# A change to a kernel

A Trainium2 kernel in raw Bass. Each change is traced through the code before it is run; then its result is given, and at the end why.

## The inputs

From the reference program:

~~~python
D_MODEL = 1024
BATCH = 1
SEQ = 256
DEPTH = 1
HEAD_DIM = 64
BRANCH_WIDTH = D_MODEL // 2
N_BRANCH = 3
CONV_WIDTH = BRANCH_WIDTH
CONV_K = 3
FOX_HEADS = BRANCH_WIDTH // HEAD_DIM
SWA_HEADS = BRANCH_WIDTH // HEAD_DIM
SWA_KV_HEADS = 2
SWA_GROUP = SWA_HEADS // SWA_KV_HEADS
WINDOW = 128
BLOCK = 128
N_BUCKETS = 32
MAX_DISTANCE = WINDOW
MEM_LEN = 256
X_HEADS = 4
X_HEAD_DIM = D_MODEL // X_HEADS
_FF_RAW = -(-8 * D_MODEL // 3)
D_FF = -(-_FF_RAW // 256) * 256
IN_COLS = (3 * CONV_WIDTH + 3 * FOX_HEADS * HEAD_DIM + FOX_HEADS
           + (SWA_HEADS + 2 * SWA_KV_HEADS) * HEAD_DIM + N_BRANCH * D_MODEL)
RMS_EPS = 1e-6
NEG_INF = -1e30
HG_HEADS = 8
HG_KEY_DIM = 128
HG_VAL_DIM = D_MODEL // HG_HEADS
HG_KEY = HG_HEADS * HG_KEY_DIM
HG_VAL = HG_HEADS * HG_VAL_DIM
HG_CHUNK = 64
SG_GROUPS = 8
SG_GROUP_DIM = 64
SG_WIDTH = SG_GROUPS * SG_GROUP_DIM
SG_CHUNK = 128
FFN_HIDDEN = ((8 * D_MODEL // 3 + 255) // 256) * 256
PLE_DIM = 256
EPS = 1e-6
def setup_inputs(seed=0):
    out = dict(first_inputs(seed))
    for name, value in second_inputs(seed + 1).items():
        if name != "x":
            out[name + "_2"] = value
    return out
def setup_inputs(seed=0):
    import zlib
    import numpy as np
    out = dict(_drawn_inputs(seed))
    spreads = {}
    factors = {'sink': 7.578,
     'xattn_norm_g': 4.187,
     'mem_norm_g': 2.726,
     'hg_norm_2': 2.713,
     'sg_ln_g_2': 2.677,
     'sg_ln_b_2': 5.68}
    for name, (base, spread) in spreads.items():
        noise = np.random.default_rng([zlib.crc32(name.encode()), seed]).standard_normal(out[name].shape)
        drawn = base * np.exp(spread * noise) if base else spread * noise
        out[name] = jnp.asarray(drawn.astype(out[name].dtype))
    for name, factor in factors.items():
        out[name] = (out[name] * factor).astype(out[name].dtype)
    return out
~~~

## The kernel

This version passes the check below. Parts that the changes do not touch are left out, as marked.

~~~python
import numpy as np
import concourse.bass as bass
from concourse import mybir
F32 = mybir.dt.float32
F32R = mybir.dt.float32r
U8 = mybir.dt.uint8
ALU = mybir.AluOpType
ACT = mybir.ActivationFunctionType
X_AXIS = mybir.AxisListType.X
P = 128
T = 256
EPS = 1e-6
# ... lines 13 to 27 left out
def constants():
    i = np.arange(P)
    ident = np.eye(P, dtype=np.float32)
# ... lines 31 to 47 left out
class Signal:
    def __init__(self, nc, name):
        self.sem, self.n, self.at = nc.alloc_semaphore(name), 0, {}
        self.counted = False
    def up(self, what):
        self.n += 1
        assert self.at.get(what, self.n) == self.n, what
        self.at[what] = self.n
        return self.sem, 1
    def on(self, what):
        return self.sem, self.at[what] if self.counted else 1
# ... lines 59 to 61 left out
    def then_inc(self, *_):
        return self
# ... lines 64 to 68 left out
def build(nc, d, out):
    def at(name, shape, dt, kb):
        return nc.alloc_sbuf_tensor_at(name, shape, dt, offset=BASE + int(kb * KB))
    def pair(name, nk, kb):
        two = at(name, [P, 2, nk, T], F32R, kb)
        return two[:, 0], two[:, 1], two
# ... lines 75 to 79 left out
    HA = pair("ha", 8, 72)
    GC = at("gc", [P, P], F32, 88)
    ident = at("ident", [P, P], F32, 88.5)
    ones = at("ones", [P, P], F32, 89)
    M3 = at("m3", [P, 384], F32, 89.5)
    masks = at("masks", [P, 5, 32], U8, 91)
    Rw = at("rw", [P, T], F32, 92)
    Rm = at("rm", [P, T], F32, 93)
    sc = at("sc", [P, 256], F32, 94.5)
    zero = sc[:, 0:1]
    epsc = sc[:, 1:2]
    eps4 = sc[:, 2:3]
    X = at("xres", [P, 8, T], F32, 96)
# ... lines 93 to 101 stand in the diff
    fq = [at(f"fq{u}", [P, 4, T], F32, 164 + 4 * u) for u in range(2)]
    fk = [at(f"fk{u}", [P, 4, T], F32, 172 + 4 * u) for u in range(2)]
    skf = at("skf", [P, 2, P], F32, 180)
    rr = at("rr", [P, T], F32, 180)
    fv = [at(f"fv{u}", [P, 2, 4, P], F32, 184 + 4 * u) for u in range(2)]
# ... lines 107 to 119 left out
    PT2 = [at(f"pt{i}", [P, 768], F32, kb) for i, kb in enumerate((140.5, 203))]
    PT = [PT2[i // 2][:, 384 * (i % 2):384 * (i % 2) + 384] for i in range(4)]
    small = at("small", [32, 768], F32, 120)
    bt = at("bt", [8, 384], F32, 124)
    mg = at("mg", [P, 2, 1024], F32, 184)
    mt = at("mt", [P, 2, 512], F32, 192)
# ... lines 126 to 134 stand in the diff
    prod = [at(f"prod{i}", [P, 2, T], F32, 156 + 2 * i) for i in range(4)]
    v = at("v", [P, 2, 1024], F32, 104)
    q = at("q", [P, 4, T], F32, 112)
# ... lines 138 to 177 left out
    relb = sc[0:32, 32:40]
    sinkc = sc[:, 8:16]
    fb = sc[:, 16:17]
    lbc = sc[:, 100:116]
    lbm = sc[:, 116:132]
    omb = sc[:, 132:148]
    gg = sc[:, 160:168]
# ... lines 185 to 190 stand in the diff
    scratch = nc.dram_tensor("rel_rows", [8, 16, 384], F32)
    scr = scratch.ap()
    x_kept = nc.dram_tensor("x_columns", [P, 8 * T], F32).ap().rearrange("p (k t) -> p k t", k=8)
    def split_sums(s):
        two = banks[s][:, :].rearrange("p (m u t) -> p m u t", u=2, t=T)
        return two[:, :, 0, :], two[:, :, 1, :]
# ... lines 197 to 201 left out
    def wide(ap):
        return ap.rearrange("p (m t) -> p m t", t=T)
    def tokens(s):
        return banks[s][:, :].rearrange("p (t n) -> p t n", t=2)
# ... lines 206 to 211 left out
    s_id, s_m, s_x = sem("ld_ident"), [sem("ld_mem0"), sem("ld_mem1")], [sem(f"ld_x{i}") for i in range(3)]
# ... lines 213 to 222 left out
    pe_turn, pe_sum, pe_score, pe_val = (signal(f"pe_{n}") for n in ("turn", "sum", "score", "value"))
    hi_done, a_split, a_evac, a_stat, a_soft, a_mix = (signal(f"act_{n}") for n in (
        "hi", "split", "evac", "stat", "soft", "mix"))
    p_pad = signal("pool_pad")
    lo_done, v_split, v_evac, v_stat, v_soft, v_mix = (signal(f"dve_{n}") for n in (
        "lo", "split", "evac", "stat", "soft", "mix"))
    units, U, loaded, fills, ring = [], {}, [], [0] * RAW, []
# ... lines 230 to 238 left out
    def cols(w, c0, n, nk_total, step=None):
        step = step or UNIT // n
        view = w.rearrange("(k p) n -> p k n", p=P)
        got = []
        for k0 in range(0, nk_total, step):
            nk = min(step, nk_total - k0)
            got.append((unit_of([(rows_in(nk), view[:, k0:k0 + nk, c0:c0 + n])], nk, n), k0, nk))
        return got
# ... lines 247 to 253 left out
    def flat(name):
        return d[name].rearrange("a k n -> (a k) n")
    w_in, w_kv = flat("w_in"), flat("w_xkv")
# ... lines 257 to 275 left out
    for i in range(6):
        U[f"gate{i}"] = cols(w_in, 3848 + 512 * i, 512, 8)
        if i == 0:
            U["cb"] = cols(w_in, 0, 512, 8)
    GATE_BANK = (1, 1, 0, 1, 0, 1)
    wb = d["w_branch"].rearrange("a b k n -> (a b) k n")
    for g in range(2):
        U[f"br{g}0"], U[f"br{g}1"] = cols(wb[0], 512 * g, 512, 4), cols(wb[1], 512 * g, 512, 4)
        wv = wb[2].rearrange("(u j p) n -> u p j n", u=2, j=4)
        parts = [((lambda r, u=u: r[64 * u:64 * u + 64, :].rearrange("p (k n) -> p k n", k=4)),
# ... lines 286 to 293 stand in the diff
        for i in range(PIECES):
            U[f"{b}g{i}"], U[f"{b}u{i}"] = (cols(flat(w), 256 * i, 256, 8) for w in (gate, up))
        for i in range(4):
            U[f"{b}d{i}"] = cols(flat(down), 256 * i, 256, 22)
# ... lines 298 to 333 left out
    def whole(name):
        return unit_done.on(("unit", U[name][-1][0]))
# ... lines 336 to 346 left out
    def sync(e):
# ... lines 348 to 355 left out
        def fetch_for(*names):
            for name in names:
                for u, _, _ in U[name]:
                    fetch(u + 2 + RAW)
# ... lines 360 to 384 left out
        for i, (u, _, _) in enumerate(U["fq"]):
            fetch(u + 2 + RAW)
            if i < 2:
                h = slice(512 * i, 512 * i + 512)
                e.dma_start(m_tm[:, :, h], m_v[:, :, h]).then_inc(s_m[i], 16)
# ... lines 390 to 396 left out
        e.dma_start(mk[:, :, :], d["c_masks"].rearrange("p (l n) -> p l n", l=5)).then_inc(s_mk, 16)
        fetch_for("cu", "gate0", "cb")
        for i in range(1, 6):
            fetch_for(f"gate{i}")
        e.wait_ge(*v_split.on("conv"))
        e.dma_start(X[:, :, :], x_kept).then_inc(s_x2, 16)
        for g in range(2):
# ... lines 404 to 410 stand in the diff
            e.wait_ge(*v_split.on(("ox", 3)))
            e.dma_start(ws[:, :, :], d["sg_w_2"].rearrange("a g t s -> t (a g) s")).then_inc(s_ws, 16)
            sgb = d["sg_b_2"].rearrange("a g t -> (a g) t").rearrange("(m u) t -> u m t", u=2)
# ... lines 414 to 439 left out
        for end, (t_, a, b) in enumerate(ENDS):
# ... lines 441 to 446 left out
    def tensor(e):
# ... lines 448 to 454 left out
        def unit(name, i, H, s, ready=None, free=None, K=8, nm=4, width=P, off=0):
            n, k0, nk = U[name][i]
            wh, wl = weights(n)
            hi_x, lo_x = H[0], H[1]
# ... lines 459 to 466 left out
            for at_, (m, kk) in enumerate(tiles):
# ... lines 468 to 471 left out
                for j, (a, b) in enumerate(((wh, hi_x), (wh, lo_x), (wl, hi_x))):
                    mm = e.matmul(ps[0:width, m * T:(m + 1) * T], a[:, kk, m * width:(m + 1) * width], b[:, off + k, :],
                                  start=k == 0 and j == 0 and m % 2 == 0, stop=k == K - 1 and j == 2,
                                  skip_group_check=True)
# ... lines 476 to 479 left out
        def piece(name, H, s, ready=None, free=None, K=8, last=False, middle=None, direct=(), early=None):
            last_wait = None
            for n, k0, nk in U[name]:
# ... lines 483 to 489 left out
                for m, kk in tiles:
# ... lines 491 to 503 left out
                    else:
                        e.matmul(banks[s][:, at_:at_ + 512], wh[:, kk, c], H[2][:, :, k, :], start=k == 0, stop=False,
                                 skip_group_check=True)
# ... lines 507 to 511 left out
        def unit_in_two(name, H, s, free):
# ... lines 513 to 516 left out
            for kk in range(nk):
                for m in range(4):
                    at_, c = banks[s][:, m * T:(m + 1) * T], slice(m * P, (m + 1) * P)
                    for j in range(2):
                        e.matmul(at_, wh[:, kk, c], H[j][:, kk, :], start=kk == 0 and j == 0 and m % 2 == 0, stop=False,
                                 skip_group_check=True)
# ... lines 523 to 528 left out
        def linear(name, H, s, ready=None, free=None, between=None, K=8, **kw):
            for i in range(len(U[name])):
                unit(name, i, H, s, ready, free if i == 0 else None, K, **kw)
                if between is not None:
                    between(i)
# ... lines 534 to 539 left out
        def unit_tm(name, i, H, s, free=None, ncol=512, K=8, off=0):
            n, k0, nk = U[name][i]
            wh, wl = weights(n)
            if free is not None:
                e.wait_ge(*free)
            arrived(n)
            for t in range(2):
                for kk in range(nk):
                    k = k0 + kk
                    for j, (a, b) in enumerate(((wh, H[0]), (wh, H[1]), (wl, H[0]))):
                        mm = e.matmul(banks[s][:, t * 512:t * 512 + ncol], b[:, off + k, t * P:(t + 1) * P],
                                      a[:, kk, 0:ncol], start=k == 0 and j == 0, stop=k == K - 1 and j == 2,
                                      skip_group_check=True)
            mm.then_inc(*unit_done.up(("unit", n)))
        def turn(name, src, s, g, free, ks=range(4)):
            if free is not None:
                e.wait_ge(*free)
            for k in ks:
                for t_ in range(2):
                    mm = e.transpose(banks[s][:, k * T + t_ * P:k * T + t_ * P + P],
                                     src[:, t_, (4 * g + k) * P:(4 * g + k + 1) * P], ident[:, :])
                if k % 2:
                    mm.then_inc(*pe_turn.up((name, g, k // 2)))
        def rows_of(name, s, free):
            e.wait_ge(*free)
            for t_ in range(2):
                e.wait_ge(*v_stat.on(("diag", name, t_)))
                mm = e.matmul(banks[s][:, t_ * P:(t_ + 1) * P], ones[:, :], n_tm[:, 0, t_ * P:(t_ + 1) * P],
                              start=t_ == 0, stop=True, skip_group_check=True)
            mm.then_inc(*pe_sum.up(f"rows {name}"))
        def column_sums(name, buf, s, free, ready):
            e.wait_ge(*free)
            e.wait_ge(*ready)
            e.matmul(banks[s][:, 0:T], ones[:, :], buf[:, 0, :], start=True, stop=True).then_inc(
                *pe_sum.up(("sums", name)))
# ... lines 575 to 602 left out
        def sums_and_ple(name, s, i, ps, ready, ple_free):
            n, _, _ = U[f"ple{i}"][0]
            wh, wl = weights(n)
            def part(q):
                t_, c = q // 2, slice(T * (q % 2), T * (q % 2) + T)
                for k in range(2):
                    for j, (a, b) in enumerate(((wh, PL[0]), (wh, PL[1]), (wl, PL[0]))):
                        mm = e.matmul(banks[ps][:, q * T:(q + 1) * T], b[:, k, t_ * P:(t_ + 1) * P], a[:, k, c],
                                      start=k == 0 and j == 0 and q % 2 == 0, stop=k == 1 and j == 2,
                                      skip_group_check=True)
# ... lines 613 to 639 left out
        for j, (a, b) in enumerate(((wh, HA[0]), (wh, HA[1]), (wl, HA[0]))):
# ... lines 641 to 644 left out
            for k in range(2):
                if j == 0 and k == 1:
                    e.wait_ge(s_x[1], 16)
                    turn("x", x_tm, 1, 0, None, (2, 3))
                    e.wait_ge(*a_split.on(("x", 0)))
                if j == 0:
                    e.wait_ge(*(a_split.on("first half") if k == 0 else hi_done.on(n)))
# ... lines 652 to 654 left out
        mm.then_inc(*unit_done.up(("unit", n)))
# ... lines 656 to 660 left out
        e.matmul(banks[3][0:8, 0:384], relb, small[:, 0:384], start=True, stop=True).then_inc(*pe_sum.up("rel"))
        unit("fq", 2, HA, 0, x_ready)
        rows_of("x", 3, v_stat.on("bt"))
        unit("fq", 3, HA, 0, x_ready)
        e.wait_ge(s_g, 16 * 11)
        e.wait_ge(*v_stat.on("gains a"))
        e.transpose(banks[3][:, 512:512 + G_N], g_tm[0:G_N, :], ident[0:G_N, 0:G_N]).then_inc(*pe_turn.up("gains b"))
# ... lines 668 to 680 stand in the diff
            if i == 0:
                e.wait_ge(*v_evac.on("fk"))
            arrived(n)
            for t_ in range(2):
                for kk in range(nk):
                    k = k0 + kk
                    for j, (a, b) in enumerate(((wh, HA[0]), (wh, HA[1]), (wl, HA[0]))):
                        mm = e.matmul(banks[1][:, 512 * t_:512 * t_ + 272], b[:, k, t_ * P:(t_ + 1) * P], a[:, kk, :],
                                      start=k == 0 and j == 0, stop=k == 7 and j == 2, skip_group_check=True)
            mm.then_inc(*unit_done.up(("unit", n)))
        def scores(p):
            if p == 0:
                e.wait_ge(*p_pad.on("heads"))
                e.wait_ge(*v_evac.on("fk"))
                e.wait_ge(*a_evac.on(("fv", 1)))
                e.wait_ge(*v_stat.on("key sums"))
                e.wait_ge(*a_stat.on("query sums"))
# ... lines 698 to 700 left out
            if p >= 1:
                e.wait_ge(*v_soft.on(("max", 2 * p - 1)))
# ... lines 703 to 710 left out
            for c, q_, n in ((0, slice(0, P), P), (P, slice(P, T), T)):
                for u in range(2):
                    qq, kk_ = sides[u]
                    mm = e.matmul(Sb[u][:, c:c + n], qq[:, q_], kk_[:, 0:n], start=c == 0, stop=True,
                                  skip_group_check=True)
# ... lines 716 to 723 stand in the diff
                e.wait_ge(*v_split.on(("y", p // 2 - 1)))
            for i in (2 * p, 2 * p + 1):
                e.wait_ge(*v_soft.on(("p", i)))
                for j in range(3):
                    c = (3 * (i % 2) + j) * P
                    mm = e.transpose(banks[3][:, c:c + P], Lb[i % 3][:, j * P:(j + 1) * P], ident[:, :])
                mm.then_inc(*pe_turn.up(("attn", i)))
        def values(j):
            e.wait_ge(*a_soft.on(("pt", 4 * j + 3)))
            if j == 2:
                e.wait_ge(*a_evac.on("sv"))
            if j >= 1:
                e.wait_ge(*v_split.on(("y", j - 1)))
# ... lines 737 to 746 left out
        def attention(t):
            if t in VALUES_AT:
                values(VALUES_AT.index(t))
            if t % 2 == 0 and 4 <= t <= 18:
                probs(t // 2 - 2)
# ... lines 752 to 758 stand in the diff
            mm = e.transpose(banks[3][:, 768 + t_ * P:768 + (t_ + 1) * P], skf[:, t_, :], ident[:, :])
        mm.then_inc(*pe_turn.up("sk"))
        unit("sq", 1, HA, 0)
        linear("cc", HA, 1, None, a_evac.on("sv"), lambda i: attention(2 + i))
        linear("cu", HA, 0, None, v_evac.on("sq"), lambda i: attention(4 + i))
# ... lines 764 to 771 left out
        e.wait_ge(*v_split.on("conv"))
        e.wait_ge(*a_soft.on(("pt", 15)))
        unit_tm("br00", 0, Y, 2, v_soft.on(("max", 15)), K=4)
        e.wait_ge(*v_split.on(("y", 1)))
        unit_tm("br01", 0, Y, 0, a_stat.on(("gate", 4)), K=4, off=4)
        e.wait_ge(*v_split.on(("y", 3)))
# ... lines 778 to 783 left out
        def turn_merged(at_):
            if at_ == 0:
                e.wait_ge(*v_stat.on(("merged", 1)))
                turn("mg", mg, 3, 1, v_evac.on("br11"))
        both(("mo0", "mo1"), MG, (0, 1), lambda k: v_split.on(("mg", k // 4)),
             (v_evac.on("br10"), v_split.on(("mg", 0))), turn_merged)
        def h_ready(name):
# ... lines 791 to 853 stand in the diff
            def norm_sums():
                column_sums(name, nsq, sums_bank, sums_free, v_stat.on(("fold", name)))
# ... lines 856 to 912 left out
        def mix_values(i):
# ... lines 914 to 919 left out
            for j in range(2):
                for m in (2 * j, 2 * j + 1):
                    c0, vv = (m % 2) * T, [v[:, w, (4 * i + m) * P:(4 * i + m + 1) * P] for w in range(2)]
                    e.matmul(B_[j][:, c0:c0 + T], vv[0], Am[:, 2 * m, :], start=m % 2 == 0, stop=False,
                             skip_group_check=True)
                    e.matmul(B_[j][:, c0 + P:c0 + T], vv[1], Am[:, 2 * m + 1, 0:P], start=False, stop=True,
                             skip_group_check=True)
                    mm = e.matmul(B_[j][:, c0:c0 + P], vv[1], Am[:, 2 * m + 1, P:T], start=False, stop=True,
                                  skip_group_check=True)
# ... lines 929 to 1018 left out
        def gate_unit(name, i, places, ready=None, free=None, by_place=False, last_free=None):
# ... lines 1020 to 1044 left out
            mm.then_inc(*unit_done.up(("unit", n)))
# ... lines 1046 to 1049 left out
        for i in range(2):
            e.wait_ge(*(a_stat.on(("ln", "post ffn")) if i == 0 else a_evac.on(("pp", 1))))
            for t_ in range(2):
                for k in range(4):
                    mm = e.transpose(banks[(1, 3)[i]][:, 512 * t_ + k * P:512 * t_ + (k + 1) * P],
                                     X[:, 4 * i + k, t_ * P:(t_ + 1) * P], ident[:, :])
            mm.then_inc(*pe_turn.up(("out", i)))
# ... lines 1057 to 1062 stand in the diff
        h = LEVEL[n]
        if h == 128:
            return a_mix.on(("am", i, n, w))
# ... lines 1066 to 1068 left out
    def scalar(e):
        def hi(n):
            if n >= len(units):
                return
            r, h, _ = slots(n)
            e.wait_ge(*loaded[n])
            if n not in ring:
                e.wait_ge(*(v_stat.on(("merged2", 1, 1)) if n == U["ple0"][0][0] else v_split.on(("prod b", PIECES - 1))))
            elif ring.index(n) >= SPLIT:
                e.wait_ge(*unit_done.on(("unit", ring[ring.index(n) - SPLIT])))
            e.activation(h, r, ACT.Copy).then_inc(*hi_done.up(n))
# ... lines 1080 to 1088 left out
        def hi_for(*names):
            for name in names:
                for u, _, _ in U[name]:
                    hi(u + 2)
# ... lines 1093 to 1103 left out
        def rs_tm(name, src, col):
            for t_ in range(2):
                e.activation(n_tm[:, t_, :], src[:, t_, :], ACT.Square,
                             accum_out=sc[:, col + t_:col + t_ + 1]).then_inc(*a_stat.up(("square", name, t_)))
            e.wait_ge(*a_stat.on(("square", name, 1)))
            e.activation(sc[:, col:col + 2], sc[:, col:col + 2], ACT.Ln, bias=epsc,
                         scale=1.0 / 1024).then_inc(*a_stat.up(("ln", name)))
            e.wait_ge(*a_stat.on(("ln", name)))
            e.activation(sc[:, col:col + 2], sc[:, col:col + 2], ACT.Exp, bias=zero,
                         scale=-0.5).then_inc(*a_stat.up(("rs", name)))
        def evac_tm(name, s, dst, col=None):
            e.wait_ge(*whole(name))
            for t_ in range(2):
                e.activation(dst(t_), banks[s][:, t_ * 512:t_ * 512 + 512], ACT.Copy,
                             scale=1.0 if col is None else sc[:, col + t_:col + t_ + 1]).then_inc(*a_evac.up((name, t_)))
# ... lines 1119 to 1127 left out
        def inverse_root(name, R, src, ready, scale=1.0 / 1024, bias=epsc):
            e.wait_ge(*ready)
            e.activation(R, src, ACT.Ln, bias=bias, scale=scale).then_inc(*a_stat.up(("ln", name)))
            e.wait_ge(*a_stat.on(("ln", name)))
            e.activation(R, R, ACT.Exp, bias=zero, scale=-0.5).then_inc(*a_stat.up(("r", name)))
# ... lines 1133 to 1143 left out
        e.activation(h[:, 0:512], r[:, 0:512], ACT.Copy).then_inc(*a_split.up("first half"))
        e.activation(HA[0][:, 1, :], banks[1][:, T:2 * T], ACT.Copy, scale=g_col("mix_norm_g", 1)).then_inc(
            *a_split.up(("x", 0)))
        e.activation(h[:, 512:1024], r[:, 512:1024], ACT.Copy).then_inc(*hi_done.up(0))
# ... lines 1148 to 1154 left out
        for g in range(2):
            e.wait_ge(*v_split.on(("x", 2 * g + 1)))
            e.activation(X[:, 4 * g:4 * g + 4, :], banks[1 + g][:, :], ACT.Copy).then_inc(*a_evac.up(("x", g)))
# ... lines 1158 to 1160 left out
        hi(5)
        e.wait_ge(*v_stat.on("lb zero"))
        e.activation(lbm, lbm, ACT.Exp, bias=zero).then_inc(*a_stat.up("lb"))
# ... lines 1164 to 1171 stand in the diff
            v_t = banks[2][:, t_ * 512:t_ * 512 + 512].rearrange("p (m u c) -> p m u c", u=2, c=64)
            for u in range(2):
                mm = e.activation(fv[u][:, t_, :, OWN[u]], v_t[:, :, u, :], ACT.Copy, scale=sc[:, 22 + t_:23 + t_])
# ... lines 1175 to 1182 stand in the diff
        for t_ in range(2):
            r_t = sc[:, 22 + t_:23 + t_]
            e.activation(skt[:, t_, :], banks[1][:, 512 * t_ + P:512 * t_ + T], ACT.Copy, scale=r_t)
            for u in range(2):
                by_parity = banks[1][:, 512 * t_ + T:512 * t_ + T + 16].rearrange("p (w m u) -> p u w m", w=2, u=2)[:, u]
                e.activation(skf[:, t_, OTHER[u]].rearrange("p (w c) -> p w c", w=2)[:, :, 0:4], by_parity, ACT.Copy,
# ... lines 1189 to 1192 left out
        mm.then_inc(*a_evac.up("sv"))
# ... lines 1194 to 1200 left out
        def softmax(i):
            kind, h = heads[i]
            L, mx = Lb[i % 3], sc[:, 64 + 8 * (i % 3):72 + 8 * (i % 3)]
# ... lines 1204 to 1207 left out
            e.activation(L[:, P:3 * P], L[:, P:3 * P], ACT.Exp, bias=mx[:, 1:2],
                         accum_out=mx[:, 3:4]).then_inc(*a_soft.up(("exp", i)))
# ... lines 1210 to 1250 left out
        for i in range(1, 6):
            for k, (u, _, _) in enumerate(U[f"gate{i}"]):
# ... lines 1253 to 1255 left out
                if i == 2 and k == 0:
                    e.wait_ge(*v_stat.on("conv"))
                    e.activation(YH[:, 0:4, :], cc[:, :, :], ACT.Copy).then_inc(*a_split.up("conv"))
                attention(t)
                t += 1
        for g in range(2):
# ... lines 1262 to 1269 left out
            e.wait_ge(*pe_turn.on(("mg", g, 1)))
            e.activation(MG[0][:, 4 * g:4 * g + 4, :], wide(banks[(1, 3)[g]][:, :]), ACT.Copy, scale=0.5).then_inc(
                *a_split.up(("mg", g)))
        def add_into(name, gain):
            for g in range(4):
                e.wait_ge(*v_evac.on((name, g)))
# ... lines 1276 to 1308 stand in the diff
        x_probs(0)
        x_softmax(2)
# ... lines 1311 to 1323 stand in the diff
        ox_hi(3)
        hi(U["xo1"][0][0] + 2)
        hi(U["xo0"][1][0] + 2)
        hi(U["xo1"][1][0] + 2)
        add_into("xo", lambda c: g_col("ffn_norm_g", c))
        def ple(i, s):
            e.wait_ge(*whole(f"ple{i}"))
            e.activation(pp[:, :, 512 * i:512 * i + 512], by_rows(s), ACT.Copy, scale=0.5).then_inc(*a_evac.up(("pp", i)))
        def ffn(b, name, ready, sums_bank, ss):
            def prod_hi(i):
                e.wait_ge(*v_stat.on((f"prod {b}", i)))
                e.activation(PR[0][:, 2 * i:2 * i + 2, :], prod[i % 4][:, :, :],
                             ACT.Copy).then_inc(*a_split.up((f"prod {b}", i)))
# ... lines 1337 to 1392 left out
        def mix_scores(i, n):
# ... lines 1394 to 1406 left out
            elif h == 128:
                for w in range(2):
                    dst = Am[:, :, P:T].rearrange("p (m w) t -> p m w t", w=2)[:, :, w, :]
# ... lines 1410 to 1431 left out
        def half_sigmoids(i, j):
            k_, g_ = ((kf, Pf), (kb, Pb))[j]
# ... lines 1434 to 1495 left out
        for t_ in range(2):
# ... lines 1497 to 1640 left out
        for end, (t_, a, b) in enumerate(ENDS):
# ... lines 1642 to 1647 left out
    def vector(e):
        def lo(n):
            if n >= len(units):
                return
            r, h, l = slots(n)
            e.wait_ge(*hi_done.on(n))
            e.tensor_tensor(l, r, h.bitcast(F32), ALU.subtract).then_inc(*lo_done.up(n))
        def lo_for(*names):
            for name in names:
                for u, _, _ in U[name]:
                    lo(u + 2)
# ... lines 1659 to 1664 left out
        def norm_lo(name, H_, gname, s, g, js=(0, 1)):
            for j in js:
                scaled_lo(name, H_, 2 * g + j, lambda k: banks[s][:, (2 * j + k) * T:(2 * j + k + 1) * T],
                          lambda c: g_col(gname, c))
        def split_lo(what, hi, lo_, src, scale=1.0):
            e.wait_ge(*a_split.on(what))
            if scale == 1.0:
                e.tensor_tensor(lo_, src, hi.bitcast(F32), ALU.subtract).then_inc(*v_split.up(what))
            else:
                e.scalar_tensor_tensor(out=lo_, in0=src, scalar=scale, in1=hi.bitcast(F32), op0=ALU.mult,
                                       op1=ALU.subtract).then_inc(*v_split.up(what))
        def diagonal(name, col):
            e.wait_ge(*a_stat.on(("rs", name)))
            for t_ in range(2):
                e.tensor_scalar(n_tm[:, 0, t_ * P:(t_ + 1) * P], ident[:, :], sc[:, col + t_:col + t_ + 1], None,
                                ALU.mult).then_inc(*v_stat.up(("diag", name, t_)))
        def rows_of(name, R, s):
            e.wait_ge(*pe_sum.on(f"rows {name}"))
            e.tensor_copy(R[:, :], banks[s][:, 0:T]).then_inc(*v_stat.up(("rows", name)))
        def evac(name, s, dst, R, scale=None, mark=True):
            e.wait_ge(*whole(name))
            if scale is None:
                mm = e.tensor_tensor(dst, wide(banks[s][:, :]), rows4(R), ALU.mult)
            else:
                mm = e.scalar_tensor_tensor(out=dst, in0=wide(banks[s][:, :]), scalar=scale, in1=rows4(R), op0=ALU.mult,
                                            op1=ALU.mult)
            mm.then_inc(*v_evac.up(name))
# ... lines 1692 to 1698 left out
        def fold(name, buf):
            e.wait_ge(*a_stat.on(("sq", name, 3)))
            e.tensor_tensor(buf[:, 0:4, :], buf[:, 0:4, :], buf[:, 4:8, :], ALU.add).then_inc(*v_stat.up(("fold4", name)))
            e.wait_ge(*v_stat.on(("fold4", name)))
            e.tensor_tensor(buf[:, 0:2, :], buf[:, 0:2, :], buf[:, 2:4, :], ALU.add).then_inc(*v_stat.up(("fold2", name)))
            e.wait_ge(*v_stat.on(("fold2", name)))
            e.tensor_tensor(buf[:, 0, :], buf[:, 0, :], buf[:, 1, :], ALU.add).then_inc(*v_stat.up(("fold", name)))
# ... lines 1706 to 1711 left out
        e.tensor_copy(GC[:, 0:16], banks[3][:, 512:528]).then_inc(*v_stat.up("gains a"))
# ... lines 1713 to 1718 left out
        e.wait_ge(*pe_sum.on("rel"))
        e.tensor_tensor(bt[:, :], banks[3][0:8, 0:384], small[0:8, 384:768], ALU.add).then_inc(*v_stat.up("bt"))
        diagonal("x", 22)
        e.tensor_scalar(sc[:, 24:26], sc[:, 22:24], 0.5, None, ALU.mult).then_inc(*v_stat.up("half r"))
# ... lines 1723 to 1726 left out
        e.wait_ge(*v_stat.on(("rows", "x")))
        evac_heads("fq", 0, fq, 0.125)
        e.wait_ge(*pe_turn.on("gains b"))
        e.tensor_copy(GC[:, 16:G_N], banks[3][:, 528:512 + G_N]).then_inc(*v_stat.up("gains b"))
        e.wait_ge(*v_stat.on("gains b"))
# ... lines 1732 to 1738 stand in the diff
        e.wait_ge(*v_stat.on("lb 1"))
        e.tensor_tensor(lbm, lbm, lbc, ALU.mult).then_inc(*v_stat.up("lb 2"))
        e.wait_ge(*v_stat.on("lb 2"))
        e.tensor_tensor(lbc, lbm, lbm, ALU.subtract).then_inc(*v_stat.up("lb 3"))
# ... lines 1743 to 1751 stand in the diff
        e.tensor_scalar(cA[0][:, :], banks[3][:, 768:1024], fb, None, ALU.add).then_inc(*v_stat.up("f logit"))
# ... lines 1753 to 1759 stand in the diff
            *v_stat.up("cumulated"))
        def row_max(i):
            kind, h = heads[i]
            w, b = kind == "fox", i % 2
            S, L, mx = Sb[b], Lb[i % 3], sc[:, 64 + 8 * (i % 3):72 + 8 * (i % 3)]
# ... lines 1765 to 1775 left out
            e.tensor_tensor_reduce(L[:, P:3 * P], S[:, P:3 * P], m1, 1.0, -3e38, ALU.add, ALU.max,
                                   mx[:, 1:2]).then_inc(*v_soft.up(("raw max", i)))
            e.wait_ge(*v_soft.on(("raw max", i)))
# ... lines 1779 to 1783 left out
        def normalize(i):
            L, mx = Lb[i % 3], sc[:, 64 + 8 * (i % 3):72 + 8 * (i % 3)]
# ... lines 1786 to 1796 left out
        def attention(t, meanwhile=None):
            pair = (t - 2, t - 1) if t % 2 == 0 and 2 <= t <= 16 else ()
# ... lines 1799 to 1865 left out
        for g in range(2):
            for i in range(3):
# ... lines 1868 to 1872 left out
                dst = merged(g) if i == 0 else mt[:, :, :]
                e.scalar_tensor_tensor(out=dst, in0=gates[:, 2 * i + g], scalar=1.0, in1=tokens(s), op0=ALU.add,
                                       op1=ALU.mult).then_inc(*v_evac.up(name))
                if i:
                    e.wait_ge(*v_evac.on(name))
                    e.tensor_tensor(merged(g), merged(g), mt[:, :, :],
                                    ALU.add).then_inc(*v_stat.up(("merged", g) if i == 2 else ("merging", g)))
# ... lines 1880 to 1886 left out
        def add_half(name, linear, s, i, gain, between=None):
            for j in range(2):
                r = X[:, 4 * i + 2 * j:4 * i + 2 * j + 2, :]
                e.wait_ge(*half(linear, j))
                e.tensor_tensor(r, wide(banks[s][:, 512 * j:512 * j + 512]), r, ALU.add).then_inc(
# ... lines 1892 to 1894 left out
            for g in (2 * i, 2 * i + 1):
                e.wait_ge(*v_evac.on((name, g)))
# ... lines 1897 to 1923 stand in the diff
            e.reciprocal(mx[:, 6:8], mx[:, 2:4]).then_inc(*v_soft.up(("xinverse", h)))
            e.wait_ge(*v_soft.on(("xinverse", h)))
            for t_ in range(2):
                mm = e.tensor_scalar(L[:, t_, :], L[:, t_, :], mx[:, 6 + t_:7 + t_], None, ALU.mult)
# ... lines 1928 to 1949 stand in the diff
        lo(U["xo1"][0][0] + 2)
        lo(U["xo0"][1][0] + 2)
        add_half("xo", "xo0", 1, 0, lambda c: g_col("ffn_norm_g", c), U["xo1"][1][0] + 2)
        add_half("xo", "xo1", 0, 1, lambda c: g_col("ffn_norm_g", c))
        def ffn(b, name, ss):
            def prod_lo(i):
                split_lo((f"prod {b}", i), PR[0][:, 2 * i:2 * i + 2, :], PR[1][:, 2 * i:2 * i + 2, :], prod[i % 4][:, :, :])
            for i in range(PIECES):
# ... lines 1958 to 1967 left out
                e.wait_ge(*a_evac.on(f"{b}g{i}"))
# ... lines 1969 to 2026 left out
        def half_gate(i, j):
            k_, g_, l_, x_ = ((kf, Pf, Qt[0], Xf), (kb, Pb, Qt[1], Xb))[j]
# ... lines 2029 to 2145 left out
        for t_ in range(2):
# ... lines 2147 to 2157 left out
        for t_ in range(2):
# ... lines 2159 to 2323 left out
        for end, (t_, a, b) in enumerate(ENDS):
# ... lines 2325 to 2382 left out
~~~

## The check

Each version is built for the chip and then run in the instruction-level simulator with its race detector on. The run must end, and the outputs must be finite and agree with the reference within bounds. A version can fail by a data race, a semaphore race, a deadlock, NaN or inf, wrong values, a read of memory that it has not written, or a refusal by the build. The simulator fills memory that was never written with NaN and refuses most reads of bytes that still belong to an earlier tile.

## Change 1, to the kernel above

~~~diff
--- before.py
+++ after.py
@@ -93,9 +93,10 @@
     x_tm = at("x_tm", [P, 2, 1024], F32, 96)
     m_tm = at("m_tm", [P, 2, 1024], F32, 104)
     n_tm = at("n_tm", [P, 2, 1024], F32, 112)
-    MN = (at("mn_hi", [P, 8, T], F32R, 144), at("mn_lo", [P, 8, T], F32R, 152))
-    xK = at("xk", [P, 8, T], F32, 120)
-    xV = at("xv", [P, 2, 1024], F32, 128)
+    MN = pair("mn", 8, 144)
+    xK = (at("xk_hi", [P, 8, T], F32R, 120), at("xk_lo", [P, 8, T], F32R, 172))
+    xV = (at("xv_hi", [P, 2, 1024], F32R, 128), at("xv_lo", [P, 2, 1024], F32R, 136))
+    join = [at(f"join{i}", [P, 2, T], F32, 200 + 2 * i) for i in range(2)]
     mk = at("mk", [P, 5, 32], F32, 160)
     g_tm = at("g_tm", [P, P], F32, 181)
     gates = at("gates", [P, 6, 2, 512], F32, 160)
@@ -126,9 +127,10 @@
     MG = (at("mg_hi", [P, 8, T], F32R, 128), at("mg_lo", [P, 8, T], F32R, 136))
     nsq = at("nsq", [P, 8, T], F32, 164)
     nh = at("nh", [P, 8, T], F32, 174)
-    xq = at("xq", [P, 8, T], F32, 184)
+    xq = (at("xq_hi", [P, 8, T], F32R, 184), at("xq_lo", [P, 8, T], F32R, 164))
     xL = [at(f"xl{i}", [P, 2, T], F32, 192 + 2 * i) for i in range(2)]
-    xPT = [at(f"xpt{i}", [P, 2, T], F32, 196 + 2 * i) for i in range(2)]
+    xPT = [(at(f"xpt_hi{i}", [P, 2, T], F32R, 196 + 2 * i), at(f"xpt_lo{i}", [P, 2, T], F32R, 180 + 2 * i))
+           for i in range(2)]
     OX = (at("ox_hi", [P, 8, T], F32R, 104), at("ox_lo", [P, 8, T], F32R, 112))
     PR = pair("pr", 22, 104)
     silu = [at(f"silu{i}", [P, 2, T], F32, 148 + 2 * i) for i in range(4)]
@@ -185,6 +187,7 @@
     st = sc[:, 176:188]
     mv = sc[:, 188:192]
     var = sc[:, 96:98]
+    xr, xr_scale, xr_minus = sc[:, 26:28], sc[:, 28:30], sc[:, 30:32]
     banks = [nc.alloc_psum_tensor(f"ps{i}", [P, 1024], F32) for i in range(4)]
     Sb = [banks[2][:, 0:512], banks[2][:, 512:1024]]
     Tb, Ob = banks[3][:, 0:512], banks[3][:, 512:1024]
@@ -286,8 +289,12 @@
                   wv[u][:, :, 512 * g:512 * g + 512]) for u in range(2)]
         U[f"br{g}2"] = [(unit_of(parts, 4, 512), 0, 4)]
     U["mo0"], U["mo1"] = cols2(flat("w_mix_out"), 0, 512, 8)
-    U["mk0"], U["mk1"] = (cols(w_kv, 512 * i, 512, 8) for i in range(2))
-    U["xq0"], U["xq1"] = (cols(flat("w_xq"), 512 * i, 512, 8) for i in range(2))
+    for i in range(4):
+        U[f"mk{i}"] = cols(w_kv, 256 * i, 256, 8)
+    for i in range(4):
+        U[f"xq{i}"] = cols(flat("w_xq"), 256 * i, 256, 8)
+    CROSS = [f"mk{i}" for i in range(4)] + [f"xq{i}" for i in range(4)]
+    CROSS_BANK = dict(zip(CROSS, (2, 3, 2, 3, 1, 0, 1, 0)))
     U["mv0"], U["mv1"] = (cols(w_kv, 1024 + 512 * i, 512, 8) for i in range(2))
     U["xo0"], U["xo1"] = cols2(flat("w_xo"), 0, 512, 8)
     def ffn_units(b, gate, up, down):
@@ -404,7 +411,7 @@
             fetch_for(f"br{g}0", f"br{g}1", f"br{g}2")
         for k in range(2):
             fetch_for_pair(e, fetch, "mo", k)
-        fetch_for("mk0", "mk1", "xq0", "xq1", "mv0", "mv1")
+        fetch_for(*CROSS, "mv0", "mv1")
         for k in range(2):
             fetch_for_pair(e, fetch, "xo", k)
         def gating_loads():
@@ -668,13 +675,12 @@
         e.wait_ge(*a_evac.on(("x", 0)))
         unit_in_two("fk", HA, 1, v_split.on(("x", 1)))
         unit("fk", 1, HA, 1)
-        e.wait_ge(s_m[0], 16)
-        e.wait_ge(*v_stat.on(("rows", "x")))
-        turn("mem", m_tm, 3, 0, v_stat.on("gains b"))
         e.wait_ge(*a_evac.on(("x", 1)))
         unit_tm("fv", 0, HA, 2, v_split.on(("x", 3)))
+        e.wait_ge(*v_stat.on(("rows", "x")))
+        e.wait_ge(*a_stat.on("memory scaled"))
+        turn("mem", m_tm, 3, 0, v_stat.on("gains b"))
         unit_tm("fv", 1, HA, 2)
-        e.wait_ge(s_m[1], 16)
         turn("mem", m_tm, 3, 1, v_split.on(("mem", 1)))
         for i, (n, k0, nk) in enumerate(U["svf"]):
             wh, wl = weights(n)
@@ -716,8 +722,6 @@
                     if c:
                         mm.then_inc(*pe_score.up(("attn", 2 * p + u)))
         def probs(p):
-            if p == 0:
-                e.wait_ge(*v_stat.on(("rows", "mem")))
             if p >= 1:
                 e.wait_ge(*a_soft.on(("pt", 2 * p - 1)))
             if p >= 2 and p % 2 == 0:
@@ -752,7 +756,7 @@
             if t % 2 == 0 and 2 <= t <= 16:
                 scores(t // 2 - 1)
         unit_in_two("sq", HA, 0, v_evac.on("fq"))
-        rows_of("mem", 3, v_split.on(("mem", 3)))
+        e.wait_ge(*v_split.on(("mem", 3)))
         e.wait_ge(*a_evac.on("sv"))
         for t_ in range(2):
             e.transpose(banks[3][:, 512 + t_ * P:512 + (t_ + 1) * P], skt[:, t_, :], ident[:, :])
@@ -791,63 +795,75 @@
             return lambda k: v_split.on((name, k // 2))
         def x_scores(h):
             S = Sb[h % 2]
-            if h % 2 == 0:
-                e.wait_ge(*v_evac.on(f"xq{h // 2}"))
+            e.wait_ge(*v_split.on(f"mk{h}"))
+            e.wait_ge(*v_split.on(f"xq{h}"))
             if h >= 2:
                 e.wait_ge(*a_soft.on(("xexp", h - 2)))
             for t_ in range(2):
                 for j in range(2):
-                    mm = e.matmul(S[:, t_ * T:(t_ + 1) * T], xq[:, 2 * h + j, t_ * P:(t_ + 1) * P], xK[:, 2 * h + j, :],
-                                  start=j == 0 and t_ == 0, stop=j == 1, skip_group_check=True)
+                    for n, (a, b) in enumerate(((0, 0), (0, 1), (1, 0))):
+                        mm = e.matmul(S[:, t_ * T:(t_ + 1) * T], xq[a][:, 2 * h + j, t_ * P:(t_ + 1) * P],
+                                      xK[b][:, 2 * h + j, :], start=j == 0 and t_ == 0 and n == 0,
+                                      stop=j == 1 and n == 2, skip_group_check=True)
             mm.then_inc(*pe_score.up(("cross", h)))
         def x_probs(h):
             e.wait_ge(*v_soft.on(("xp", h)))
-            if h >= 1:
-                e.wait_ge(*a_soft.on(("xpt", h - 1)))
+            if h >= 2:
+                e.wait_ge(*v_soft.on(("xpt lo", h - 2 if h == 2 else h - 1)))
             for kt in range(2):
                 for t_ in range(2):
-                    mm = e.transpose(Tb[:, kt * T + t_ * P:kt * T + t_ * P + P], xL[h % 2][:, t_, kt * P:(kt + 1) * P],
-                                     ident[:, :])
+                    mm = e.transpose(x_turned(h)[:, kt * T + t_ * P:kt * T + t_ * P + P],
+                                     xL[h % 2][:, t_, kt * P:(kt + 1) * P], ident[:, :])
             mm.then_inc(*pe_turn.up(("cross", h)))
         def x_values(h):
             O = x_out(h)
-            e.wait_ge(*a_soft.on(("xpt", h)))
-            e.wait_ge(*a_evac.on((f"mv{h // 2}", 1)))
+            e.wait_ge(*v_soft.on(("xpt lo", h)))
+            if h == 0:
+                e.wait_ge(*v_soft.on(("xpt lo", 1)))
+            e.wait_ge(*v_split.on(f"mv{h // 2}"))
             if h == 2:
                 e.wait_ge(*v_split.on(("ox", 0)))
             for dt_ in range(2):
                 for kt in range(2):
-                    mm = e.matmul(O[:, dt_ * T:(dt_ + 1) * T], xV[:, kt, h * 256 + dt_ * P:h * 256 + (dt_ + 1) * P],
-                                  xPT[h % 2][:, kt, :], start=kt == 0 and dt_ == 0, stop=kt == 1, skip_group_check=True)
+                    for n, (a, b) in enumerate(((0, 0), (0, 1), (1, 0))):
+                        mm = e.matmul(O[:, dt_ * T:(dt_ + 1) * T], xV[a][:, kt, h * 256 + dt_ * P:h * 256 + (dt_ + 1) * P],
+                                      xPT[h % 2][b][:, kt, :], start=kt == 0 and dt_ == 0 and n == 0,
+                                      stop=kt == 1 and n == 2, skip_group_check=True)
             mm.then_inc(*pe_val.up(("cross", h)))
         def ox_ready(k):
             return v_split.on(("ox", k // 2))
-        linear("mk0", MN, 2, None, v_evac.on("br12"))
-        linear("mk1", MN, 3, None, v_split.on(("mg", 1)))
-        unit("xq0", 0, HA, 1, h_ready("mo"), v_evac.on(("mo", 3)))
-        column_sums("xattn", nsq, 2, v_evac.on("mk0"), v_stat.on(("fold", "xattn")))
-        unit("xq0", 1, HA, 1, h_ready("mo"))
-        linear("xq1", HA, 0, None, v_evac.on(("mo", 1)))
+        cross_free = dict(zip(CROSS, (v_evac.on("br12"), v_split.on(("mg", 1)), v_evac.on("mk0"), v_evac.on("mk1"),
+                                      v_evac.on(("mo", 3)), v_evac.on(("mo", 1)), v_evac.on("xq0"), v_evac.on("xq1"))))
+        for name in CROSS:
+            piece(name, MN if name in CROSS[:4] else HA, CROSS_BANK[name], h_ready("mo") if name == "xq0" else None,
+                  cross_free[name])
+            if name == "xq0":
+                e.wait_ge(*v_evac.on("mk2"))
+                e.wait_ge(*v_stat.on(("fold", "xattn")))
+                for t_ in range(2):
+                    mm = e.matmul(banks[2][:, t_:t_ + 1], nsq[:, 0, t_ * P:(t_ + 1) * P], ones[:, 0:1], start=t_ == 0,
+                                  stop=True, skip_group_check=True)
+                mm.then_inc(*pe_sum.up(("sums", "xattn")))
         e.wait_ge(*a_stat.on(("ln", "xattn")))
-        e.wait_ge(*v_evac.on("mk1"))
+        e.wait_ge(*v_evac.on("mk3"))
         x_scores(0)
         x_scores(1)
-        unit_tm("mv0", 0, MN, 1, v_evac.on("xq0"))
+        unit_tm("mv0", 0, MN, 1, v_evac.on("xq2"))
         x_probs(0)
         x_scores(2)
         x_probs(1)
         x_scores(3)
         unit_tm("mv0", 1, MN, 1)
-        unit_tm("mv1", 0, MN, 0, v_evac.on("xq1"))
+        unit_tm("mv1", 0, MN, 0, v_evac.on("xq3"))
         x_values(0)
         x_values(1)
         x_probs(2)
         unit_tm("mv1", 1, MN, 0)
         x_probs(3)
-        unit("xo0", 0, OX, 1, ox_ready, a_evac.on(("mv0", 1)))
+        unit("xo0", 0, OX, 1, ox_ready, v_split.on("mv0"))
         x_values(2)
         x_values(3)
-        unit("xo1", 0, OX, 0, ox_ready, a_evac.on(("mv1", 1)))
+        unit("xo1", 0, OX, 0, ox_ready, v_split.on("mv1"))
         unit("xo0", 1, OX, 1, ox_ready)
         unit("xo1", 1, OX, 0, ox_ready)
         def ffn(b, ss, ready, free_of, sums_bank, sums_free, name):
@@ -1057,6 +1073,8 @@
         gate_unit("pg1", 0, pg1_at, None, v_evac.on(("down", 3, 1)), True, a_stat.on(("tg", 0)))
         gate_unit("pg1", 1, pg1_at, by_place=True)
     VALUES_AT = (7, 11, 15, 19)
+    def x_turned(h):
+        return Ob if h == 1 else Tb
     def x_out(h):
         return Sb[h // 2] if h % 2 else Ob
     def mix_taken(i, n, w=None):
@@ -1164,8 +1182,16 @@
         hi_for("fk")
         e.wait_ge(*a_evac.on(("x", 1)))
         e.dma_start(x_kept, X[:, :, :]).then_inc(s_kept, 16)
+        e.wait_ge(*pe_sum.on("rows x"))
+        for i in range(2):
+            e.wait_ge(s_m[i], 16)
+        rs_tm("mem", m_tm, 20)
+        e.wait_ge(*a_stat.on(("rs", "mem")))
+        for t_ in range(2):
+            mm = e.activation(m_tm[:, t_, :], m_tm[:, t_, :], ACT.Copy, scale=sc[:, 20 + t_:21 + t_])
+        mm.then_inc(*a_stat.up("memory scaled"))
+        hi_for("fv")
         norm_hi("mem", MN, "mem_norm_g", 3, 0)
-        hi_for("fv")
         e.wait_ge(*whole("fv"))
         e.wait_ge(*p_pad.on("heads"))
         for t_ in range(2):
@@ -1175,8 +1201,6 @@
             mm.then_inc(*a_evac.up(("fv", t_)))
         norm_hi("mem", MN, "mem_norm_g", 3, 1)
         hi(U["svf"][0][0] + 2)
-        e.wait_ge(*pe_sum.on("rows x"))
-        rs_tm("mem", m_tm, 20)
         hi(U["svf"][1][0] + 2)
         e.wait_ge(*whole("svf"))
         e.wait_ge(s_kept, 16)
@@ -1276,33 +1300,42 @@
                 scaled_hi(name, HA, g, lambda k: X[:, 2 * g + k, :], gain)
         hi(U["mo1"][1][0])
         hi(U["mk0"][0][0])
-        hi(U["mk0"][1][0])
+        hi(U["mk1"][0][0])
         add_into("mo", lambda c: g_col("xattn_norm_g", c))
         tables("natural_log_exp_and_others")
         hi(U["mk0"][0][0] + 2)
         squares("xattn", X, nsq, lambda g: v_evac.on(("mo", g)))
-        hi(U["mk0"][1][0] + 2)
-        hi_for("mk1")
-        hi(U["xq0"][0][0] + 2)
-        inverse_root("xattn", Rw[:, :], banks[2][:, 0:T], pe_sum.on(("sums", "xattn")))
+        def joined(p):
+            name, t = CROSS[p], join[p % 2]
+            dst = (xK if p < 4 else xq)[0][:, 2 * (p % 4):2 * (p % 4) + 2, :]
+            e.wait_ge(*whole(name))
+            if p >= 2:
+                e.wait_ge(*v_split.on(CROSS[p - 2]))
+            e.activation(t[:, :, :], split_sums(CROSS_BANK[name])[1], ACT.Copy).then_inc(*a_evac.up(name))
+            e.wait_ge(*v_evac.on(name))
+            e.activation(dst, t[:, :, :], ACT.Copy).then_inc(*a_split.up(name))
+        for p in range(1, 8):
+            hi(U[CROSS[p]][0][0] + 2)
+            joined(p - 1)
+            if p == 5:
+                inverse_root("xattn", xr, banks[2][:, 0:2], pe_sum.on(("sums", "xattn")))
+        joined(7)
         def x_softmax(h):
             b = h % 2
             L, mx, S = xL[b], sc[:, 64 + 8 * b:72 + 8 * b], Sb[b]
             e.wait_ge(*v_soft.on(("xmax", h)))
             for t_ in range(2):
                 mm = e.activation(L[:, t_, :], S[:, t_ * T:(t_ + 1) * T], ACT.Exp, bias=mx[:, t_:t_ + 1],
-                                  accum_out=mx[:, 2 + t_:3 + t_])
+                                  scale=xr_scale[:, t_:t_ + 1], accum_out=mx[:, 2 + t_:3 + t_])
             mm.then_inc(*a_soft.up(("xexp", h)))
         def x_probs(h):
             e.wait_ge(*pe_turn.on(("cross", h)))
             if h >= 2:
                 e.wait_ge(*pe_val.on(("cross", h - 2)))
-            e.activation(xPT[h % 2][:, :, :], Tb, ACT.Copy).then_inc(*a_soft.up(("xpt", h)))
+            e.activation(xPT[h % 2][0][:, :, :], wide(x_turned(h)), ACT.Copy).then_inc(*a_soft.up(("xpt", h)))
         def ox_hi(h):
             e.wait_ge(*pe_val.on(("cross", h)))
             e.activation(OX[0][:, 2 * h:2 * h + 2, :], wide(x_out(h)), ACT.Copy).then_inc(*a_split.up(("ox", h)))
-        hi(U["xq0"][1][0] + 2)
-        hi_for("xq1")
         x_softmax(0)
         x_softmax(1)
         hi(U["mv0"][0][0] + 2)
@@ -1311,13 +1344,13 @@
         x_probs(1)
         x_softmax(3)
         hi(U["mv0"][1][0] + 2)
-        evac_tm("mv0", 1, lambda t_: xV[:, t_, 0:512], 20)
+        evac_tm("mv0", 1, lambda t_: xV[0][:, t_, 0:512])
         hi(U["mv1"][0][0] + 2)
         ox_hi(0)
         ox_hi(1)
         x_probs(2)
         hi(U["mv1"][1][0] + 2)
-        evac_tm("mv1", 0, lambda t_: xV[:, t_, 512:1024], 20)
+        evac_tm("mv1", 0, lambda t_: xV[0][:, t_, 512:1024])
         x_probs(3)
         hi(U["xo0"][0][0] + 2)
         ox_hi(2)
@@ -1732,7 +1765,6 @@
         gam = GC[:, G_AT["lb_gamma_fwd_2"]:G_AT["lb_gamma_fwd_2"] + 16]
         e.tensor_tensor(lbm, gam, gam, ALU.subtract).then_inc(*v_stat.up("lb zero"))
         lo_for("fk")
-        norm_lo("mem", MN, "mem_norm_g", 3, 0)
         evac_heads("fk", 1, fk, 1.0)
         e.wait_ge(*a_stat.on("lb"))
         e.reciprocal(lbc, lbm).then_inc(*v_stat.up("lb 1"))
@@ -1743,9 +1775,9 @@
         e.wait_ge(*v_stat.on("lb 3"))
         e.tensor_scalar(omb, lbc, -1.0, 1.0, ALU.mult, ALU.add).then_inc(*v_stat.up("lb"))
         lo_for("fv")
+        norm_lo("mem", MN, "mem_norm_g", 3, 0)
         norm_lo("mem", MN, "mem_norm_g", 3, 1)
         lo_for("svf")
-        diagonal("mem", 20)
         lo(U["sq"][0][0] + 2)
         e.wait_ge(*pe_turn.on("sk"))
         e.wait_ge(s_fb, 64)
@@ -1753,7 +1785,6 @@
         e.tensor_copy(sk[:, :], banks[3][:, 512:768]).then_inc(*v_evac.up("sk"))
         e.wait_ge(*v_stat.on("f logit"))
         e.tensor_scalar(cB[:, :], cA[0][:, :], 0.0, None, ALU.min).then_inc(*v_stat.up("f min"))
-        rows_of("mem", Rm, 3)
         e.wait_ge(*v_stat.on("f min"))
         e.wait_ge(*a_stat.on("f log"))
         e.tensor_tensor_scan(cumc[:, :], cB[:, :], cA[1][:, :], 0.0, ALU.add, ALU.subtract).then_inc(
@@ -1897,27 +1928,39 @@
                 scaled_lo(name, HA, g, lambda k: X[:, 2 * g + k, :], gain)
         lo(U["mo1"][1][0])
         lo(U["mk0"][0][0])
-        lo(U["mk0"][1][0])
+        lo(U["mk1"][0][0])
         e.wait_ge(s_x2, 16)
         add_half("mo", "mo0", 0, 0, lambda c: g_col("xattn_norm_g", c))
         add_half("mo", "mo1", 1, 1, lambda c: g_col("xattn_norm_g", c))
-        e.wait_ge(*v_stat.on(("rows", "mem")))
-        lo_for("mk0")
-        fold("xattn", nsq)
-        evac("mk0", 2, xK[:, 0:4, :], Rm)
-        lo_for("mk1")
-        evac("mk1", 3, xK[:, 4:8, :], Rm)
-        lo(U["xq0"][0][0] + 2)
-        lo(U["xq0"][1][0] + 2)
-        e.wait_ge(*a_stat.on(("r", "xattn")))
-        evac("xq0", 1, xq[:, 0:4, :], Rw, 0.0625)
+        lo(U["mk0"][0][0] + 2)
+        def joined(p):
+            name, t = CROSS[p], join[p % 2]
+            k_ = slice(2 * (p % 4), 2 * (p % 4) + 2)
+            hi_x, lo_x = xK if p < 4 else xq
+            e.wait_ge(*a_evac.on(name))
+            e.tensor_tensor(t[:, :, :], split_sums(CROSS_BANK[name])[0], t[:, :, :], ALU.add).then_inc(*v_evac.up(name))
+            e.wait_ge(*v_evac.on(name))
+            if p == 4:
+                e.wait_ge(*pe_sum.on(("sums", "xattn")))
+            split_lo(name, hi_x[:, k_, :], lo_x[:, k_, :], t[:, :, :])
+        for p in range(1, 8):
+            lo(U[CROSS[p]][0][0] + 2)
+            if p == 1:
+                fold("xattn", nsq)
+            joined(p - 1)
+            if p == 5:
+                e.wait_ge(*a_stat.on(("r", "xattn")))
+                e.tensor_scalar(xr_scale, xr, 0.0625, None, ALU.mult)
+                e.tensor_scalar(xr_minus, xr, -0.0625, None, ALU.mult).then_inc(*v_stat.up("cross scales"))
+        joined(7)
         def x_max(h):
             mx = sc[:, 64 + 8 * (h % 2):72 + 8 * (h % 2)]
             e.wait_ge(*pe_score.on(("cross", h)))
             e.reduce_max(mx[:, 0:2], Sb[h % 2].rearrange("p (t n) -> p t n", t=2), X_AXIS).then_inc(
                 *v_soft.up(("raw xmax", h)))
             e.wait_ge(*v_soft.on(("raw xmax", h)))
-            e.tensor_scalar(mx[:, 0:2], mx[:, 0:2], -1.0, None, ALU.mult).then_inc(*v_soft.up(("xmax", h)))
+            e.wait_ge(*v_stat.on("cross scales"))
+            e.tensor_tensor(mx[:, 0:2], mx[:, 0:2], xr_minus, ALU.mult).then_inc(*v_soft.up(("xmax", h)))
         def x_scale(h):
             L, mx = xL[h % 2], sc[:, 64 + 8 * (h % 2):72 + 8 * (h % 2)]
             e.wait_ge(*a_soft.on(("xexp", h)))
@@ -1928,22 +1971,36 @@
             mm.then_inc(*v_soft.up(("xp", h)))
         def ox_lo(h):
             split_lo(("ox", h), OX[0][:, 2 * h:2 * h + 2, :], OX[1][:, 2 * h:2 * h + 2, :], wide(x_out(h)))
-        lo_for("xq1")
+        def xpt_lo(h):
+            e.wait_ge(*a_soft.on(("xpt", h)))
+            e.tensor_tensor(xPT[h % 2][1][:, :, :], wide(x_turned(h)), xPT[h % 2][0][:, :, :].bitcast(F32),
+                            ALU.subtract).then_inc(*v_soft.up(("xpt lo", h)))
+        def xv_lo(i):
+            c = slice(512 * i, 512 * i + 512)
+            e.wait_ge(*a_evac.on((f"mv{i}", 1)))
+            for t_ in range(2):
+                mm = e.tensor_tensor(xV[1][:, t_, c], tokens(1 - i)[:, t_, :], xV[0][:, t_, c].bitcast(F32), ALU.subtract)
+            mm.then_inc(*v_split.up(f"mv{i}"))
         x_max(0)
         x_max(1)
-        evac("xq1", 0, xq[:, 4:8, :], Rw, 0.0625)
         x_scale(0)
         x_scale(1)
         lo(U["mv0"][0][0] + 2)
+        xpt_lo(0)
         x_max(2)
+        xpt_lo(1)
         x_max(3)
         x_scale(2)
         lo(U["mv0"][1][0] + 2)
         x_scale(3)
+        xv_lo(0)
         lo(U["mv1"][0][0] + 2)
         ox_lo(0)
         ox_lo(1)
+        xpt_lo(2)
         lo(U["mv1"][1][0] + 2)
+        xv_lo(1)
+        xpt_lo(3)
         lo(U["xo0"][0][0] + 2)
         ox_lo(2)
         ox_lo(3)
~~~

### Trace

1. The hunks, in order.
 - Allocations: `MN` becomes a pair at 144. `xK` and `xV` gain lo halves (172, 136), `join` is added at 200/202, `xq` gains a lo half at 164, `xPT` lo halves at 180/182. `sc` columns 26:32 become `xr`, `xr_scale`, `xr_minus`.
 - Units: `mk` and `xq` become eight 256-wide units, with `CROSS_BANK`; the fetch list follows.
 - PE: the memory turn moves after `fv` unit 0 and waits "memory scaled". The rows matmul for mem and its wait in `probs(0)` go. Cross scores and values take three products; the sums become two columns of banks[2].
 - ACT: memory is scaled in place; `joined`, scaled softmax, hi copies.
 - DVE: the mem diagonal and rows go; `joined`, cross scales, `xpt_lo` and `xv_lo` come.

2. Unit numbering. `hi(U["mk0"][0][0] + 2)` used two units per 512 columns of eight k-tiles, so UNIT is 2048 and a 256-wide unit of eight tiles is one unit. Old count: 2×2 + 2×2 = 8; new count: 8. ACT does mk0, mk1, then mk0+2 = mk2; the loop p=1 gives mk3, p=4 gives xq0+2 = xq2, p=7 gives xq3+2, the second mv0 unit. The next line is `hi(U["mv0"][0][0] + 2)`, the first mv1 unit. DVE `lo` runs the same sequence. No unit is skipped or repeated.

3. Memory path, deadlock. ACT waits `pe_sum.on("rows x")`; PE issues that before `fk`, needing only earlier work. ACT then waits both `s_m`, which sync issues among the `fq` fetches. After "memory scaled", `hi_for("fv")` converts the svf units and needs fv unit 0 done. On PE that unit stands before `turn("mem", m_tm, 3, 0, ...)`, which needs "memory scaled", already signalled, and "gains b". It does not stand behind turn 1. DVE does `lo_for("fv")`, then both `norm_lo`; turn 1 waits `v_split.on(("mem", 1))`. No cycle.

4. Memory path, data. `rs_tm` squares into n_tm, whose x diagonal PE read under "rows x". The reciprocal root is waited by `a_stat.on(("rs", "mem"))` before the in-place scale. The turns wait for the second scale; ACT is strict FIFO, so the first is covered. Keys and values both come from the normalized MN, so dropping `Rm` and column 20 from the evacuations is consistent.

5. Removed wait in `probs(0)`. Rows mem stood on DVE after the "sk" and "f logit" reads of banks[3][512:1024]. Does `probs(0)`, writing columns 0:768, still follow them? It waits `v_soft.on(("p", i))`, an increment of a later instruction in the same strict FIFO DVE queue, after the "cumulated" scan. The reads are covered. The old mem rows are no longer written, and `v_split.on(("mem", 3))` protects the turn's last reads.

6. `piece` and `joined`. `H[2]` is needed: both MN and HA are pairs now. `piece` writes 512 columns per m; `split_sums` gives columns 0:256 and 512:768, and 256:512 and 768:1024. ACT copies the second set to `join`, DVE adds the first with only one PSUM input, ACT makes hi, DVE subtracts for lo. `joined(p)` for p≥2 waits `v_split.on(CROSS[p - 2])` before reusing the slot: p=2 waits mk0, p=7 waits xq1. Banks: mk2 waits v_evac mk0, mk3 waits mk1, xq2 waits xq0, xq3 waits xq1; DVE's add follows ACT's read. xq0 in bank 1 waits ("mo", 3) and xq1 in bank 0 waits ("mo", 1). The tail of `piece` is left out; `whole` is used on it as for other units.

7. Cycle in the loop? ACT at p=3 waits for mk2 done, needing v_evac mk0, which came from `joined(0)` at p=1. At p=6 it needs xq1 done; PE stands before xq1 at v_evac mk2 and the fold. DVE folds at p=1 and evacuates mk2 at p=3, both earlier. DVE `joined(4)` waits the sums, which then follow. DVE at p=5 waits ("r", "xattn"), which ACT issues after its `joined(4)`. It closes.

8. Aliases. xq_lo 164–172 lies on nsq; its first write, p=4, follows `e.wait_ge(*pe_sum.on(("sums", "xattn")))`. xK_lo 172–180 and xPT_lo 180–184 lie on gates, whose last printed reads are DVE merges whose `v_evac` increment DVE itself waits for before these writes, and on old fk and skf. xV_lo 136–144 lies on MG lo, read by mo before the mk pieces on PE. join 1 ends at 204, over PT2 from 203, whose PE reads precede mk. Other tenants of 200–204 and of `sc` 26:32 are in left-out allocations and cannot be settled. Later nsq, nh and PR use is behind xo on PE.

9. Sums. `banks[2][:, t_:t_ + 1]` gets nsq[:, 0, half] as stationary and ones[:, 0:1], so the output partition is the token. Both are F32. The first start clears the bits; the second column, with start off, overwrites, as the Trainium skill's PSUM page states. mk2 is drained first, and scores(0) wait ("ln", "xattn"). xr is positive, so -0.0625·r·max is the right bias for scale 0.0625·r.

10. `xr_scale` has no increment of its own; is it visible to ACT? `xr_minus` follows it with "cross scales", `x_max` waits on that, and ACT waits `xmax`. Strict FIFO on DVE orders the first write before the later signals. DVE's own read of xr_minus has the wait.

11. Scores and turns. PE waits v_split of mk{h} and xq{h}. For h=2 it waits xexp 0. x_turned(1) is Ob, and x_values(0), which writes Ob, waits `xpt lo` 0 and 1. x_probs(2) rewrites Tb after xpt lo 0; x_probs(3) after xpt lo 2. x_values(1) writes Sb[0], holding scores(2): xpt lo 1 follows ACT's `x_probs(1)`, behind `x_softmax(2)`. x_values(3) writes Sb[1] after xpt 3, behind softmax 3. xPT hi for h=2 waits pe_val 0, and its lo follows hi. Three products with one start per bank are right.

12. Tail order. DVE: xpt_lo 0, x_max 2, xpt_lo 1, x_max 3; PE: probs 0, scores 2, probs 1, scores 3; ACT: probs 0, softmax 2, probs 1, softmax 3. They mesh. xv_lo(0) reads bank 1 through `tokens(1 - i)` after ("mv0", 1); xo0 now waits v_split mv0, xo1 v_split mv1. x_values(0) needs xv_lo(0), which needs no later PE work. xv_lo(1) precedes x_values(2). No cycle.

13. Operand rules. Matmul operands are F32R with F32R, hi and lo both written through F32R views; subtractions bitcast hi to F32. PSUM inputs per DVE instruction: one. Slices are full-partition. No refusal is visible.

14. Weighing. No printed line gives a fault. The riskiest access is xq_lo over nsq, closed by the p==4 wait on the sums; next is x_values(0) over Ob, closed by the wait on xpt lo 1. What remains open is unseen tenants of `sc` 26:32 and of 200–204. The forecast is a pass.

Verdict before the run: it passes the check (chance of passing: 80 in 100).

### Result

The version passed the check. It also gave the right result on a Trainium2 chip.

## Why change 1 passed

A near version failed with a data race:

~~~text
RaceCondition: Single-core race (core 0)
WRITE(xq_lo_118) without proper synchronization with prior op READ(nsq_115) which is PE instruction #1638, but this WRITE is only synchronized with PE instructions through #1637.
Prior Instruction I-2413 :  PE Matmult wait:S[dve_stat]>=40 out=[dt.float32@ps2_set:[[1024, 128], [1, 1]]] in=[dt.float32@ones_61_set:[[128, 128], [1, 1]], dt.float32@nsq_115_set:[[2048, 128], [1, 128]]] start_tensor_calc=True stop_tensor_calc=True tile_size=(128, 128) tile_position=(0, 0) 
[cut]
~~~

From that version to this one:

~~~diff
--- before.py
+++ after.py
@@ -1941,4 +1941,6 @@
             e.tensor_tensor(t[:, :, :], split_sums(CROSS_BANK[name])[0], t[:, :, :], ALU.add).then_inc(*v_evac.up(name))
             e.wait_ge(*v_evac.on(name))
+            if p == 4:
+                e.wait_ge(*pe_sum.on(("sums", "xattn")))
             split_lo(name, hi_x[:, k_, :], lo_x[:, k_, :], t[:, :, :])
         for p in range(1, 8):
~~~

The easiest place to break was the low half of the cross queries. `xq` gains `xq_lo` at 164, 8 KiB, exactly the bytes of `nsq`, which is also at 164. PE still reads `nsq[:, 0, t_ * P:(t_ + 1) * P]` for the token sums, and DVE writes `xq_lo` in `split_lo` at p = 4. `split_lo` alone waits for ACT's hi copy of xq0. That chain reaches PE only through the completion of xq0's matmuls, and the sums are issued after `piece` for xq0, so nothing in it covers them. The line that closes it is `e.wait_ge(*pe_sum.on(("sums", "xattn")))` under `if p == 4:`.

The near version lacks only those two lines. Its message names that pair: WRITE(xq_lo_118) against READ(nsq_115), PE instruction #1638, with the write synchronized with PE only through #1637. The prior instruction is a Matmult with ones_61 and a one-column output in ps2, which is the sums matmul. The pair comes from the message. The rule that engines run in parallel and are ordered only by semaphores is in the Trainium skill's architecture page. That the near version would harm a chip is not run.

The trace in hindsight. The forecast was right. Step 8 decided it: it found `xq_lo` over `nsq` and quoted the wait that the near version lacks; step 14 ranked that access first. Step 7 shows the wait adds no cycle, since the fold at p = 1 and mk2's evacuation at p = 3 precede it.

Steps 2 and 6 rested partly on left-out lines (the unit size and the tail of `piece`), and step 8 left the tenants of 200–204 and of `sc` 26:32 open. The pass settles these for the simulator's check; the chip run separately gave the right result.

To carry over. When a change lays a new buffer over one that another engine still reads, check that the writer's wait covers the reader's last instruction, not just an earlier instruction on that reader's queue.
